# A change to a kernel

A Trainium2 kernel in raw Bass. Each change is traced through the code before it is run; then its result is given, and at the end why.

## The inputs

From the reference program:

~~~python
D_MODEL = 1024
BATCH = 1
SEQ = 512
DEPTH = 4
N_MIXERS = 3
N_NSA = (DEPTH + 2) // 3
N_SGU = (DEPTH + 1) // 3
N_POOL = DEPTH // 3
RMS_EPS = 1e-6
LN_EPS = 1e-5
NEG_INF = -1e30
FORCE_SCORE = 1e9
NSA_HEADS = 16
NSA_KV_GROUPS = 4
NSA_HPG = NSA_HEADS // NSA_KV_GROUPS
NSA_HEAD_DIM = D_MODEL // NSA_HEADS
CMP_BLOCK = 32
CMP_STRIDE = 16
CMP_HIDDEN = 4 * NSA_HEAD_DIM
SEL_BLOCK = 64
SEL_TOPN = 16
WINDOW = 512
NSA_QBLOCK = 64
NSA_IN = NSA_HEADS * NSA_HEAD_DIM + 6 * NSA_KV_GROUPS * NSA_HEAD_DIM + 3 * NSA_HEADS
ROPE_THETA = 500000.0
ROPE_DIM = NSA_HEAD_DIM // 4
SGU_GROUPS = 8
SGU_WIDTH = D_MODEL
SGU_GROUP_DIM = SGU_WIDTH // SGU_GROUPS
SGU_CHUNK = 128
POOL_WINDOWS = (2, 4, 8, 16)
POOL_GROUPS = len(POOL_WINDOWS)
POOL_WIDTH = D_MODEL
POOL_GROUP_DIM = POOL_WIDTH // POOL_GROUPS
FFN_HIDDEN = -(-8 * D_MODEL // (3 * 256)) * 256
kernel_name = 'hybrid_nsa_gmlp_pool_swiglu_trunk'
~~~

The reference program's inputs, by name, type and shape:

~~~text
x: float32 [1, 512, 1024]
positions: int32 [1, 512]
mix_norm: float32 [4, 1024]
ffn_norm: float32 [4, 1024]
final_norm: float32 [1024]
nsa_w_in: float32 [2, 1024, 2608]
nsa_cmp_pos_k: float32 [2, 32, 64]
nsa_cmp_k_w1: float32 [2, 2048, 256]
nsa_cmp_k_w2: float32 [2, 256, 64]
nsa_cmp_pos_v: float32 [2, 32, 64]
nsa_cmp_v_w1: float32 [2, 2048, 256]
nsa_cmp_v_w2: float32 [2, 256, 64]
nsa_w_out: float32 [2, 1024, 1024]
sgu_w_in: float32 [1, 1024, 2048]
sgu_ln_g: float32 [1, 1024]
sgu_ln_b: float32 [1, 1024]
sgu_w_s: float32 [1, 8, 128, 128]
sgu_b_s: float32 [1, 8, 128]
sgu_w_out: float32 [1, 1024, 1024]
pool_w_in: float32 [1, 1024, 1024]
pool_w_grp: float32 [1, 4, 256, 256]
pool_scale: float32 [1, 1024]
pool_w_out: float32 [1, 1024, 1024]
ffn_w_gate_up: float32 [4, 1024, 5632]
ffn_w_down: float32 [4, 2816, 1024]
~~~

## The kernel

This version passes the check below. Parts that the changes do not touch are left out, as marked.

~~~python
from contextlib import ExitStack
import numpy as np
import concourse.bass as bass
from concourse import mybir
F32 = mybir.dt.float32
F32R = mybir.dt.float32r
BF16 = mybir.dt.bfloat16
I32 = mybir.dt.int32
ALU = mybir.AluOpType
ACT = mybir.ActivationFunctionType
AX = mybir.AxisListType
P = 128
S = 512
D = 1024
MT = D // P
TT = S // P
HEADS, GROUPS, DH = 16, 4, 64
NCMP = 32
HIDDEN_TILES = 22
PARTS = (8, 8, 6)
BW = 1024
RING = 4
RAW = 2
AHEAD = RING - 1
KCW = S + 16
POOL_PAD = 16
RMS_EPS, LN_EPS, NEG = 1e-6, 1e-5, -1e30
ROPE_THETA, ROPE_DIM = 500000.0, 16
# ... lines 29 to 31 left out
(KC, VC, KS, KWIN, W1K, W1V, W2, Q, GATE, V, NSA_OUT) = (0, 2, 4, 6, 8, 12, 16, 17, 25, 26, 30)
SGU_V, SGU_WS, SGU_U, SGU_OUT = 0, 8, 9, 17
# ... lines 34 to 38 left out
PAR = {}
# ... lines 40 to 44 left out
PAR_COLS = _at
CON = {"ident": 0, "swap": 128, "causal": 256, "tril": 384, "cmask": 512, "end": 512 + TT * P}
CON_COLS = CON["end"]
class Plan:
    def __init__(self, mixers):
        self.mixers = mixers
        self.mix, self.ffn, self.nsa = [], [], []
        b = a = 0
        for kind, _ in mixers:
# ... lines 54 to 59 left out
        self.blocks = b
# ... lines 61 to 66 left out
        up = self.ffn[l] + sum(2 * n + MT for n in PARTS[:p])
        return up, up + 2 * PARTS[p]
# ... lines 69 to 78 stand in the diff
    out = []
    for i in range(ITEMS):
        n = HEADS_PER_PACK[i % TT]
        out += [(i, 0, 1)] + [(i, r, n) for r in range(1, 9, n)]
# ... lines 83 to 89 stand in the diff
def rank(p):
    return sum(1 for k in range(p + 1) if BY_DVE[k] == BY_DVE[p])
# ... lines 92 to 99 stand in the diff
    with ctx:
        home = {}
# ... lines 102 to 105 left out
        def over(name, shape, base, at):
            return nc.alloc_sbuf_tensor_at(name, shape, F32, offset=home[base] + 4 * at)
        def sem(name):
            return ctx.enter_context(nc.semaphore(name))
        x = sb("x", [P, MT, S], F32)
        xs_hi = sb("xs_hi", [P, MT, S], F32R)
        xs_lo = sb("xs_lo", [P, MT, S], F32R)
        raw = sb("raw", [P, RAW, BW], F32)
        w_hi = sb("w_hi", [P, RING, BW], F32R)
        w_lo = sb("w_lo", [P, RING, BW], F32R)
        hid_hi = sb("hid_hi", [P, MT, S], F32R)
        hid_lo = sb("hid_lo", [P, MT, S], F32R)
        mix_hi = sb("mix_hi", [P, MT, S], F32R)
# ... lines 119 to 124 left out
        work2 = sb("work2", [P, 2, S], F32)
        rope = sb("rope", [P, 2, S], F32)
        sm_hi = sb("sm_hi", [P, GROUPS, 4 * DH], F32R)
        sm_lo = sb("sm_lo", [P, GROUPS, 4 * DH], F32R)
        par = sb("par", [P, PAR_COLS], F32)
        ident = sb("ident", [P, P], F32)
        tril = sb("tril", [P, P], BF16)
        ones = sb("ones", [P, P], F32R)
        swap = sb("swap", [P, P], F32R)
        ident_b = sb("ident_b", [P, P], BF16)
        causal_b = sb("causal_b", [P, P], BF16)
# ... lines 136 to 139 left out
        nmax = sb("nmax", [P, 4, 4], F32)
# ... lines 141 to 148 left out
        bank = [ctx.enter_context(nc.psum_tensor(f"bank{i}", [P, S], F32)) for i in range(4)]
        pair = ctx.enter_context(nc.psum_tensor("bank45", [P, 2, S], F32))
# ... lines 151 to 158 stand in the diff
        vbd = [vstat[:, 0:4 * VW], vstat[:, 4 * VW:8 * VW], vbd2[:, :], vbd3[:, :]]
        key_hi = hid_hi[:, :, :].rearrange("p (r g) t -> p r g t", r=2)
        key_lo = hid_lo[:, :, :].rearrange("p (r g) t -> p r g t", r=2)
# ... lines 162 to 164 left out
        qf = big[:, 0:MT * S].rearrange("p (m t) -> p m t", m=MT)
        sgu_v = big[:, 0:TT * D].rearrange("p (t c) -> p t c", t=TT)
        sq_hi = sm_hi[:, 0:2, :].rearrange("p a b -> p (a b)")
        sq_lo = sm_lo[:, 0:2, :].rearrange("p a b -> p (a b)")
# ... lines 169 to 180 stand in the diff
            return ap.bitcast(F32)
        def tile(t, m):
# ... lines 183 to 187 left out
        raw_full = [sem(f"raw_full{i}") for i in range(RAW)]
        par_full, con_full, pos_full, x_full, bs_full = (sem(n) for n in (
            "par_full", "con_full", "pos_full", "x_full", "bs_full"))
        out_done = sem("out_done")
        w_hi_ready, w_lo_ready = sem("w_hi_ready"), sem("w_lo_ready")
        block_done = sem("block_done")
        taken = sem("taken")
        xs_hi_ready, xs_lo_ready = sem("xs_hi_ready"), sem("xs_lo_ready")
        sq_step = sem("sq_step")
        sq_hi_ready, sq_lo_ready = sem("sq_hi_ready"), sem("sq_lo_ready")
        norm_sum, var_ready, std_ready, norm_step = (sem(n) for n in (
            "norm_sum", "var_ready", "std_ready", "norm_step"))
# ... lines 200 to 204 left out
        rq_hi_ready, rq_lo_ready, swapped, rot_b, rotated = (sem(n) for n in (
# ... lines 206 to 208 left out
        cm_full, cm_hi_ready, cm_lo_ready = sem("cm_full"), sem("cm_hi_ready"), sem("cm_lo_ready")
        ch_full, ch_hi_ready = sem("ch_full"), sem("ch_hi_ready")
        kcmp_hi, vcmp_full = sem("kcmp_hi"), sem("vcmp_full")
        vbd_zero, vbd_ready, val_ones = sem("vbd_zero"), sem("vbd_ready"), sem("val_ones")
        gate_turned, gate_ready, gate_masked = sem("gate_turned"), sem("gate_ready"), sem("gate_masked")
        q_hi_ready, q_lo_ready = sem("q_hi_ready"), sem("q_lo_ready")
        score_ready, max_ready, cmax_ready, prob_ready = (sem(n) for n in (
            "score_ready", "max_ready", "cmax_ready", "prob_ready"))
        prob_t, pt_act, pt_dve, pv_done = sem("prob_t"), sem("pt_act"), sem("pt_dve"), sem("pv_done")
# ... lines 218 to 225 stand in the diff
        pool_step, d_full, d_hi, d_lo, y_hi, y_lo, z_pad = (sem(n) for n in (
            "pool_step", "d_full", "d_hi", "d_lo", "y_hi", "y_lo", "z_pad"))
        y_out = sem("y_out")
        def wait_copied(eng, a, p):
            if p >= 0:
                eng.wait_ge(pt_dve if BY_DVE[p] else pt_act,
                            a * (DVE_PACKS if BY_DVE[p] else ACT_PACKS) + rank(p))
        norm_of_mixer = lambda l: 2 * l
        norm_of_ffn = lambda l: 2 * l + 1
        def wait_past(eng, sem_, value):
            if not (type(value) is int and value <= 0):
                eng.wait_ge(sem_, value)
# ... lines 238 to 299 left out
            def attention(l, a):
                for i in range(ITEMS):
                    e = ITEMS * a + i
                    gp.wait_ge(cs_scaled, e + 1)
                    wait_past(gp, osum_t, e)
                    nc.gpsimd.tensor_tensor(osum, branch[:, 0, :], branch[:, 1, :], ALU.add).then_inc(cs_added, 1)
                    gp.wait_ge(w_scaled, e + 1)
                    gp.wait_ge(cs_added, e + 1)
                    nc.gpsimd.tensor_tensor(osum, osum, branch[:, 2, :], ALU.add).then_inc(osum_ready, 1)
# ... lines 309 to 318 left out
        def _(act):
# ... lines 320 to 327 left out
            def split_after(b, slot):
                split(b + AHEAD, (slot + AHEAD) % RING)
# ... lines 330 to 332 left out
            def sum_split(n):
                act.wait_ge(sq_step, (2 * MT - 1) * (n + 1))
                nc.scalar.activation(sq_hi, work[:, 0, :], ACT.Copy).then_inc(sq_hi_ready, 1)
            def root(n):
                act.wait_ge(var_ready, 2 * (n + 1))
                nc.scalar.activation(rstat[:, :], vstat[:, :], ACT.Sqrt).then_inc(std_ready, 1)
            def out_projection(l):
                n, b0 = norm_of_ffn(l), plan.out_block(l)
                s0 = b0 % RING
                with act.Fori(0, MT // RING) as i:
                    for k in range(RING):
                        split_after(i * RING + (b0 + k), (s0 + k) % RING)
                        xs_high(n, i * RING + k)
# ... lines 346 to 384 left out
            def nsa(l, a):
# ... lines 386 to 451 left out
                for j in range(4):
                    if j == 3:
# ... lines 454 to 532 stand in the diff
                    nc.scalar.activation(mix_hi[:, m, :], tmp[:, 3, :], ACT.Copy).then_inc(mix_hi_ready, 1)
                out_projection(l)
# ... lines 535 to 584 left out
        def _(dve):
# ... lines 586 to 590 left out
            def split_after(b, slot):
                split(b + AHEAD, (slot + AHEAD) % RING)
# ... lines 593 to 597 left out
            def sum_split(n):
                dve.wait_ge(sq_hi_ready, n + 1)
                nc.vector.tensor_tensor(sq_lo, work[:, 0, :], f32(sq_hi), ALU.subtract).then_inc(sq_lo_ready, 1)
# ... lines 601 to 611 left out
            def norm(n):
                dve.wait_ge(norm_sum, n + 1)
                nc.vector.tensor_scalar(vstat[:, 0:S], bank[4][:, :], 1.0 / D, RMS_EPS, ALU.mult, ALU.add
                                        ).then_inc(var_ready, 1)
                nc.vector.tensor_scalar(vstat[:, S:S + 2 * TT], bank[5][:, 0:2 * TT], 1.0 / D, RMS_EPS, ALU.mult,
                                        ALU.add).then_inc(var_ready, 1)
                dve.wait_ge(std_ready, n + 1)
                both = work[:, :, :].rearrange("p a b -> p (a b)")[:, 0:S + 2 * TT]
                rsqrt_steps(vstat[:, :], rstat[:, :], both, norm_step, 5 * n)
# ... lines 621 to 623 left out
            def out_projection(l):
                n, b0 = norm_of_ffn(l), plan.out_block(l)
                s0 = b0 % RING
                with dve.Fori(0, MT // RING) as i:
                    for k in range(RING):
                        b, slot, m = i * RING + (b0 + k), (s0 + k) % RING, i * RING + k
                        split_after(b, slot)
                        add_residual(m, b, slot)
                        dve.wait_ge(taken, b + 1)
                        xs_low(n, m, m + MT * n)
# ... lines 634 to 679 left out
            def nsa(l, a):
# ... lines 681 to 780 left out
                split_after(b, slot)
                dve.wait_ge(block_done, b + 1)
# ... lines 783 to 794 stand in the diff
                                        ).then_inc(gate_masked, 1)
# ... lines 796 to 839 stand in the diff
                    dve.wait_ge(den_step, 4 * (i0 + i) + 2)
                    wait_past(dve, cs_added, i0 + i)
                    nc.vector.tensor_tensor(
                        branch[:, 0:2, :].rearrange("p c (j v) -> p c j v", v=DH), o[:, :, :, 0:DH],
                        d.unsqueeze(3).broadcast_to([P, 2, 4, DH]), ALU.mult).then_inc(cs_scaled, 1)
                def normalize_w(i):
# ... lines 846 to 852 stand in the diff
                    dve.wait_ge(den_step, 4 * (i0 + i) + 4)
                    wait_past(dve, osum_ready, i0 + i)
                    nc.vector.tensor_tensor(
                        branch[:, 2, :].rearrange("p (j v) -> p j v", v=DH), o[:, :, 0:DH],
                        d.unsqueeze(2).broadcast_to([P, 4, DH]), ALU.mult).then_inc(w_scaled, 1)
                def out_low(i):
                    g, t = i // TT, i % TT
                    tiles = (slice(None), slice(2 * g, 2 * g + 2), bass.ts(t, P))
# ... lines 861 to 895 stand in the diff
                split_after(B + SGU_WS, (B + SGU_WS) % RING)
                dve.wait_ge(taken, B + 8)
                for t in range(TT):
                    nc.vector.bn_aggr(mv[:, t, :], bnst[:, t, :, :].rearrange("p a b -> p (a b)")).then_inc(ln_step, 1)
                dve.wait_ge(ln_step, TT)
                nc.vector.tensor_scalar(lstd[:, 0, :], mv[:, :, 1], LN_EPS, None, ALU.add).then_inc(ln_var, 1)
                dve.wait_ge(ln_std, 1)
                rsqrt_steps(lstd[:, 0, :], lstd[:, 1, :], lstd[:, 2, :], ln_step, TT)
# ... lines 904 to 915 stand in the diff
                        out=bias_t[:, bass.ts(g, P)], in0=bank[4 + g // 4][:, bass.ts(g % 4, P)],
                        scalar=col("ln_b", g), in1=bs_t[:, bass.ts(g, P)], op0=ALU.mult, op1=ALU.add
# ... lines 918 to 925 stand in the diff
                    dve.wait_ge(taken, B + SGU_U)
                    nc.vector.scalar_tensor_tensor(
# ... lines 928 to 930 left out
                        op0=ALU.mult, op1=ALU.add).then_inc(sv_ready, 1)
                    dve.wait_ge(sv_ready, m + 1)
# ... lines 933 to 1035 left out
        def _(pe):
            def mm(out_, w, v, start, stop):
                return nc.tensor.matmul(out_, w, v, start=start, stop=stop)
            def mm3(out_, w, v, start, stop):
                mm(out_, w[0], v[0], start, False)
                mm(out_, w[0], v[1], False, False)
                return mm(out_, w[1], v[0], False, stop)
            def wslot(slot, at, n=P):
                return w_hi[:, slot, at:at + n], w_lo[:, slot, at:at + n]
            def open_block(b):
# ... lines 1046 to 1054 stand in the diff
                last.then_inc(block_done, 1)
            xs = lambda k: (xs_hi[:, k, :], xs_lo[:, k, :])
            hid = lambda k: (hid_hi[:, k, :], hid_lo[:, k, :])
            mix = lambda k: (mix_hi[:, k, :], mix_lo[:, k, :])
            def norm(n):
                pe.wait_ge(sq_lo_ready, n + 1)
                if n == 0:
                    pe.wait_ge(ones_ready, 1)
                mm(bank[4][:, :], ones[:, :], sq_hi, True, False)
                mm(bank[4][:, :], ones[:, :], sq_lo, False, True)
                for t in range(TT):
# ... lines 1066 to 1077 stand in the diff
                    up, down = plan.part_block(l, p)
                    s0 = up % RING
                    t0 = HIDDEN_TILES * l + 8 * p
                    first = 0
                    if p == 0:
# ... lines 1083 to 1086 left out
                        first = 1
# ... lines 1088 to 1095 left out
            def swap_rows(rho):
                pe.wait_ge(rq_lo_ready, rho + 1)
                if not (type(rho) is int and rho == 0):
# ... lines 1099 to 1114 stand in the diff
                B = plan.mix[l]
# ... lines 1116 to 1142 left out
                for q in range(2):
                    last = mm3(bank[6][:, 0:DH], (ch_hi[:, 2 + q, :], ch_lo[:, 2 + q, :]),
                               wslot(slot, 2 * P + q * DH, DH), q == 0, q == 1)
                last.then_inc(block_done, 1)
                with pe.Fori(0, 2) as i:
                    for k in range(RING):
                        project(i * RING + (B + Q + k), (B + Q + k) % RING, MT, xs)
                        if k:
                            swap_rows(i * RING + (14 * a + 6 + k - 1))
# ... lines 1152 to 1221 stand in the diff
                    pe.wait_ge(osum_ready, i0 + i + 1)
                    wait_past(pe, o_lo_ready, i0 + i)
# ... lines 1224 to 1266 stand in the diff
                n = norm_of_mixer(l)
# ... lines 1268 to 1302 left out
def _tiles(w, nk=MT):
# ... lines 1304 to 1339 left out
        both = np.stack([gate, lin], axis=1)
# ... lines 1341 to 1350 left out
    def put(name, v, at=0):
# ... lines 1352 to 1365 left out
    half = ROPE_DIM // 2
# ... lines 1367 to 1378 left out
    half = ROPE_DIM // 2
# ... lines 1380 to 1394 left out
    plan = Plan(mixers)
# ... lines 1396 to 1411 left out
~~~

## The check

Each version is built for the chip and then run in the instruction-level simulator with its race detector on. The run must end, and the outputs must be finite and agree with the reference within bounds. A version can fail by a data race, a semaphore race, a deadlock, NaN or inf, wrong values, a read of memory that it has not written, or a refusal by the build. The simulator fills memory that was never written with NaN and refuses most reads of bytes that still belong to an earlier tile. The race detector takes semaphore waits and drains, with what follows from them, as order. Queue order serves between TensorE's matmuls and transposes, except in the row-tile case below; on another engine it does not order a compute instruction's write after an earlier compute instruction's read, whatever the distance. It also counts as data races, when nothing orders them, two engines on one PSUM bank and 32-partition quadrant, reads included; two matmuls from different row tiles of one tiling mode into one bank and quadrant; and two Pool instructions in which different Q7 cores both read or both write the same 16 partitions, the cores being counted from each operand's start partition. A wait on an engine's compute instruction covers its earlier compute instructions. Most reads of SBUF or PSUM bytes last written under another tensor's name are refused, padding included.

## Change 1, to the kernel above

~~~diff
--- before.py
+++ after.py
@@ -69,10 +69,6 @@
     def norm_blocks(self, n):
         return self.out_block(n // 2) if n % 2 else self.part_block(n // 2 - 1, 2)[1]
 ITEMS = GROUPS * TT
-UNITS = 9 * ITEMS
-TURN, MULT = 3, 5
-POST_CS, POST_W, SUM_T, OUT_T = 10, 14, 17, 18
-LAST = 9 * (ITEMS - 1) + OUT_T + 1
 HEADS_PER_PACK = (4, 2, 1, 1)
 VW = DH + 1
 def packs_of_layer():
@@ -83,7 +79,13 @@
     return out
 PACKS = packs_of_layer()
 NPACKS = len(PACKS)
-PACK_OF = {9 * i + r + q: (p, q, q == n - 1) for p, (i, r, n) in enumerate(PACKS) for q in range(n)}
+FIRST = [next(p for p, k in enumerate(PACKS) if k[0] == i) for i in range(ITEMS)]
+LAST_S = [max(p for p, k in enumerate(PACKS) if k[0] == i and k[1] <= 4) for i in range(ITEMS)]
+LAST_W = [max(p for p, k in enumerate(PACKS) if k[0] == i) for i in range(ITEMS)]
+TURN, MULT = 2, 3
+SCALE, SUM_T, OUT_T = MULT + 1, MULT + 3, MULT + 4
+Q_HI = 5
+STEPS = NPACKS + OUT_T
 BY_DVE = [r >= 5 for _, r, _ in PACKS]
 DVE_PACKS = sum(BY_DVE)
 ACT_PACKS = NPACKS - DVE_PACKS
@@ -92,8 +94,8 @@
 def pack_width(p):
     i, r, n = PACKS[p]
     return P if r == 0 else n * P * (i % TT + 1)
-def packs_through(i, r):
-    return PACK_OF[9 * i + r][0] + 1
+def items_at(s, marks, lag):
+    return [i for i in range(ITEMS) if marks[i] + lag == s]
 def build(nc, x_in, positions, stream, params, consts, b_s, out, mixers=MIXERS):
     plan = Plan(mixers)
     ctx = ExitStack()
@@ -151,8 +153,8 @@
         bank += [pair[:, 0, :], pair[:, 1, :]]
         bank += [ctx.enter_context(nc.psum_tensor(f"bank{i}", [P, S], F32)) for i in (6, 7)]
         tmp = tmp_all[:, 0:4 * S].rearrange("p (k t) -> p k t", k=4)
-        q_st = xs_hi[:, 0:4, :]
-        q_by_half = q_st.rearrange("p (jj h) t -> p h jj t", h=2)
+        q_home = [mix_hi[:, 4:8, :], mix_hi[:, 4:8, :], xs_hi[:, 0:4, :], xs_hi[:, 0:4, :]]
+        q_by_half = [q.rearrange("p (jj h) t -> p h jj t", h=2) for q in q_home]
         val = tmp_all[:, :].rearrange("p (t b c) -> p t b c", t=TT, c=VW)
         prob, pt = attn[:, 0:4, :], attn[:, 4:8, :]
         osum = branch[:, 3, :]
@@ -169,12 +171,9 @@
         ch_hi = sm_hi[:, 2:4, :].rearrange("p a (b n) -> p (a b) n", b=2)
         ch_lo = sm_lo[:, 2:4, :].rearrange("p a (b n) -> p (a b) n", b=2)
         vc_f = tmp[:, 3, 0:VW]
-        ws_hi = sm_hi[:, :, :].rearrange("p a b -> p (a b)")
-        ws_lo = sm_lo[:, :, :].rearrange("p a b -> p (a b)")
+        ws = over("ws", [P, 8 * P], "hid_hi", 0)
         bias_t = work[:, :, :].rearrange("p a b -> p (a b)")
         bs_t = work2[:, :, :].rearrange("p a b -> p (a b)")
-        v_hi = hid_hi[:, :, :].rearrange("p m t -> p (m t)").rearrange("p (t c) -> p t c", t=TT)
-        v_lo = hid_lo[:, :, :].rearrange("p m t -> p (m t)").rearrange("p (t c) -> p t c", t=TT)
         con = big[:, 0:CON_COLS]
         rrow, rcol = rstat[:, 0:S], rstat[:, S:S + 2 * TT].rearrange("p (t c) -> p t c", c=2)
         def f32(ap):
@@ -218,8 +217,8 @@
         den_step, cs_scaled, w_scaled, cs_added, osum_ready = (sem(n) for n in (
             "den_step", "cs_scaled", "w_scaled", "cs_added", "osum_ready"))
         osum_t, o_hi_ready, o_lo_ready = sem("osum_t"), sem("o_hi_ready"), sem("o_lo_ready")
-        v_gelu, ln_step, ln_var, ln_std, vn_ready, vn_hi, vn_lo = (sem(n) for n in (
-            "v_gelu", "ln_step", "ln_var", "ln_std", "vn_ready", "vn_hi", "vn_lo"))
+        v_gelu, ln_step, ln_var, ln_std, vn_ready, row_sums = (sem(n) for n in (
+            "v_gelu", "ln_step", "ln_var", "ln_std", "vn_ready", "row_sums"))
         ws_masked, bias_ready, u_gelu, mixed, sv_ready, mix_full, mix_hi_ready, mix_lo_ready = (
             sem(n) for n in ("ws_masked", "bias_ready", "u_gelu", "mixed", "sv_ready", "mix_full",
                              "mix_hi_ready", "mix_lo_ready"))
@@ -454,79 +453,79 @@
                         act.wait_ge(gate_turned, a + 1)
                         for t in range(TT):
                             nc.scalar.activation(gates[:, t, :, :].rearrange("p a b -> p (a b)"),
-                                                 bank[6][:, P * t:P * t + 3 * HEADS], ACT.Sigmoid,
+                                                 bank[(B + V) % RING][:, P * t:P * t + 3 * HEADS], ACT.Sigmoid,
                                                  scale=rcol[:, t, 0:1]).then_inc(gate_ready, 1)
                     split_after(B + V + j, (B + V + j) % RING)
-                act.wait_ge(block_done, B + V + 4)
+                    if j >= 2:
+                        queries_high(a, 2 * (j - 2))
+                        queries_high(a, 2 * (j - 2) + 1)
                 attention(l, a)
                 out_projection(l)
+            def queries_high(a, i):
+                g, t = i // TT, i % TT
+                for h in range(2):
+                    nc.scalar.activation(q_by_half[g][64 * h:64 * h + 64, h, :, bass.ts(t, P)],
+                                         qf[64 * h:64 * h + 64, 2 * g:2 * g + 2, bass.ts(t, P)],
+                                         ACT.Copy, scale=DH ** -0.5).then_inc(q_hi_ready, 1)
             def attention(l, a):
-                u0, i0 = UNITS * a, ITEMS * a
-                def queries_high(i):
-                    g, t = i // TT, i % TT
-                    for h in range(2):
-                        nc.scalar.activation(q_by_half[64 * h:64 * h + 64, h, :, bass.ts(t, P)],
-                                             qf[64 * h:64 * h + 64, 2 * g:2 * g + 2, bass.ts(t, P)],
-                                             ACT.Copy, scale=DH ** -0.5).then_inc(q_hi_ready, 1)
-                def copy_pack(x):
-                    p, _, whole = PACK_OF[x]
-                    if whole and not BY_DVE[p]:
-                        act.wait_ge(prob_t, u0 + x + 1)
-                        wait_past(act, pv_done, NPACKS * a + p - 3)
+                p0, i0 = NPACKS * a, ITEMS * a
+                def copy_pack(p):
+                    if not BY_DVE[p]:
                         w = pack_width(p)
+                        act.wait_ge(prob_t, p0 + p + 1)
+                        wait_past(act, pv_done, p0 + p - 3)
                         nc.scalar.activation(pt[:, p % 4, 0:w], bank[2 + p % 2][:, 0:w], ACT.Copy
                                              ).then_inc(pt_act, 1)
-                def exponents(s):
-                    act.wait_ge(max_ready, u0 + s + 1)
-                    if s % 9 == 0:
-                        nc.scalar.activation(prob[:, s % 4, 0:P], prob[:, s % 4, 0:P], ACT.Exp).then_inc(prob_ready, 1)
+                def exponents(p):
+                    i, r, n = PACKS[p]
+                    act.wait_ge(max_ready, p0 + p + 1)
+                    if r == 0:
+                        nc.scalar.activation(prob[:, p % 4, 0:P], prob[:, p % 4, 0:P], ACT.Exp).then_inc(prob_ready, 1)
                     else:
-                        w = P * (s // 9 % TT + 1)
-                        wait_past(act, prob_t, u0 + s - 3)
-                        nc.scalar.activation(prob[:, s % 4, 0:w], bank[s % 2][:, 0:w], ACT.Exp,
-                                             bias=nmax[:, s % 4, 0:1]).then_inc(prob_ready, 1)
+                        w = P * (i % TT + 1)
+                        wait_past(act, prob_t, p0 + p - 3)
+                        for j in range(n):
+                            last = nc.scalar.activation(prob[:, p % 4, bass.ts(j, w)], bank[p % 2][:, bass.ts(j, w)],
+                                                        ACT.Exp, bias=nmax[:, p % 4, j:j + 1])
+                        last.then_inc(prob_ready, 1)
                 def out_high(i):
                     g, t = i // TT, i % TT
                     act.wait_ge(osum_t, i0 + i + 1)
                     nc.scalar.activation(mix_hi[:, 2 * g:2 * g + 2, bass.ts(t, P)],
                                          bank[7][:, 0:2 * P].rearrange("p (m q) -> p m q", m=2), ACT.Copy
                                          ).then_inc(o_hi_ready, 1)
-                queries_high(0)
-                for s in range(LAST):
-                    if 0 <= s - TURN < UNITS:
+                for s in range(STEPS):
+                    if 0 <= s - TURN < NPACKS:
                         copy_pack(s - TURN)
-                    if s < UNITS:
+                    if s < NPACKS:
                         exponents(s)
-                        if s % 9 == 5 and s // 9 + 1 < ITEMS:
-                            queries_high(s // 9 + 1)
-                    if s >= OUT_T and (s - OUT_T) % 9 == 0:
-                        out_high((s - OUT_T) // 9)
+                    for i in items_at(s, FIRST, -Q_HI):
+                        if i >= TT:
+                            queries_high(a, i)
+                    for i in items_at(s, LAST_W, OUT_T):
+                        out_high(i)
             def sgu(l):
-                B = plan.mix[l]
-                sum_split(norm_of_mixer(l))
+                B, n = plan.mix[l], norm_of_mixer(l)
+                sum_split(n)
                 for half in range(2):
                     for j in range(4):
                         b = B + 4 * half + j
+                        if half == 0 and j == 2:
+                            root(n)
+                            act.dma_start(bs_t, b_s.partition_broadcast(P)).then_inc(bs_full, 16)
                         split_after(b, b % RING)
-                        if half == 0 and j == 0:
-                            root(norm_of_mixer(l))
-                            act.dma_start(bs_t, b_s.partition_broadcast(P)).then_inc(bs_full, 16)
-                            act.wait_ge(norm_step, 5 * (norm_of_mixer(l) + 1))
+                    if half == 0:
+                        act.wait_ge(norm_step, 5 * (n + 1))
                     act.wait_ge(block_done, B + 4 * half + 4)
                     for t in range(TT):
-                        nc.scalar.activation(sgu_v[:, t, bass.ts(half, S)], bank[(B + t) % RING][:, :],
+                        src = bank[4 + t] if half else bank[(B + t) % RING]
+                        nc.scalar.activation(sgu_v[:, t, bass.ts(half, S)], src[:, :],
                                              ACT.Gelu_apprx_tanh, scale=rcol[:, t, 0:1]).then_inc(v_gelu, 1)
                 split_after(B + SGU_WS, (B + SGU_WS) % RING)
                 act.wait_ge(ln_var, 1)
                 nc.scalar.activation(lstd[:, 1, :], lstd[:, 0, :], ACT.Sqrt).then_inc(ln_std, 1)
-                for t in range(TT):
-                    act.wait_ge(vn_ready, t + 1)
-                    nc.scalar.activation(v_hi[:, t, :], sgu_v[:, t, :], ACT.Copy).then_inc(vn_hi, 1)
-                    if t < 3:
-                        split_after(B + SGU_U + t, (B + SGU_U + t) % RING)
                 for m in range(MT):
-                    if m + 3 < MT:
-                        split_after(B + SGU_U + m + 3, (B + SGU_U + m + 3) % RING)
+                    split_after(B + SGU_U + m, (B + SGU_U + m) % RING)
                     act.wait_ge(taken, B + SGU_U + m + 1)
                     nc.scalar.activation(tmp[:, 1, :], tmp[:, 0, :], ACT.Gelu_apprx_tanh).then_inc(u_gelu, 1)
                     act.wait_ge(mix_full, m + 1)
@@ -783,12 +782,15 @@
                 nc.vector.tensor_copy(work2[:, 0, :], bank[slot][:, :]).then_inc(taken, 1)
                 for j in range(4):
                     split_after(B + V + j, (B + V + j) % RING)
+                    if j >= 2:
+                        queries_low(a, 2 * (j - 2))
+                        queries_low(a, 2 * (j - 2) + 1)
                 dve.wait_ge(vbd_ready, 16 * (a + 1))
                 nc.vector.memset(val[:, :, :, DH:VW], 1.0).then_inc(val_ones, 1)
                 dve.wait_ge(block_done, B + V + 4)
                 for t in range(TT):
                     nc.vector.tensor_scalar(val[:, t, :, 0:DH],
-                                            bank[(B + V + t) % RING][:, :].rearrange("p (b c) -> p b c", c=DH),
+                                            bank[4 + t][:, :].rearrange("p (b c) -> p b c", c=DH),
                                             rcol[:, t, 0:1], None, ALU.mult).then_inc(taken, 1)
                 dve.wait_ge(gate_ready, 4 * (a + 1))
                 nc.vector.tensor_scalar(gates[:, 0, 0, :], gates[:, 0, 0, :], col("anyvalid", 0), None, ALU.mult
@@ -796,44 +798,45 @@
                 dve.wait_ge(gate_masked, a + 1)
                 attention(l, a)
                 out_projection(l)
+            def queries_low(a, i):
+                g, t = i // TT, i % TT
+                for h in range(2):
+                    dve.wait_ge(q_hi_ready, 2 * (ITEMS * a + i) + h + 1)
+                    nc.vector.scalar_tensor_tensor(
+                        out=q_by_half[g][64 - 64 * h:128 - 64 * h, h, :, bass.ts(t, P)],
+                        in0=qf[64 * h:64 * h + 64, 2 * g:2 * g + 2, bass.ts(t, P)], scalar=DH ** -0.5,
+                        in1=f32(q_by_half[g][64 * h:64 * h + 64, h, :, bass.ts(t, P)]), op0=ALU.mult,
+                        op1=ALU.subtract).then_inc(q_lo_ready, 1)
             def attention(l, a):
-                u0, i0 = UNITS * a, ITEMS * a
-                def queries_low(i):
-                    g, t = i // TT, i % TT
-                    for h in range(2):
-                        dve.wait_ge(q_hi_ready, 2 * (i0 + i) + h + 1)
-                        nc.vector.scalar_tensor_tensor(
-                            out=q_by_half[64 - 64 * h:128 - 64 * h, h, :, bass.ts(t, P)],
-                            in0=qf[64 * h:64 * h + 64, 2 * g:2 * g + 2, bass.ts(t, P)], scalar=DH ** -0.5,
-                            in1=f32(q_by_half[64 * h:64 * h + 64, h, :, bass.ts(t, P)]), op0=ALU.mult,
-                            op1=ALU.subtract).then_inc(q_lo_ready, 1)
-                def maximum(s):
-                    dve.wait_ge(score_ready, u0 + s + 1)
-                    if s % 9 == 0:
-                        sc = bank[s % 2][:, 0:P].rearrange("p (j n) -> p j n", j=4)
-                        nc.vector.tensor_reduce(nmax[:, s % 4, :], sc, AX.X, ALU.max, negate=True
+                p0, i0 = NPACKS * a, ITEMS * a
+                def maximum(p):
+                    i, r, n = PACKS[p]
+                    dve.wait_ge(score_ready, p0 + p + 1)
+                    if r == 0:
+                        sc = bank[p % 2][:, 0:P].rearrange("p (j n) -> p j n", j=4)
+                        nc.vector.tensor_reduce(nmax[:, p % 4, :], sc, AX.X, ALU.max, negate=True
                                                 ).then_inc(cmax_ready, 1)
-                        dve.wait_ge(cmax_ready, i0 + s // 9 + 1)
-                        wait_past(dve, prob_t, u0 + s - 3)
+                        dve.wait_ge(cmax_ready, i0 + i + 1)
+                        wait_past(dve, prob_t, p0 + p - 3)
                         nc.vector.tensor_tensor(
-                            prob[:, s % 4, 0:P].rearrange("p (j n) -> p j n", j=4), sc,
-                            nmax[:, s % 4, :].unsqueeze(2).broadcast_to([P, 4, NCMP]), ALU.add
+                            prob[:, p % 4, 0:P].rearrange("p (j n) -> p j n", j=4), sc,
+                            nmax[:, p % 4, :].unsqueeze(2).broadcast_to([P, 4, NCMP]), ALU.add
                         ).then_inc(max_ready, 1)
                     else:
-                        nc.vector.tensor_reduce(nmax[:, s % 4, 0:1], bank[s % 2][:, 0:P * (s // 9 % TT + 1)], AX.X,
+                        sc = bank[p % 2][:, 0:pack_width(p)]
+                        nc.vector.tensor_reduce(nmax[:, p % 4, 0:n], sc.rearrange("p (j w) -> p j w", j=n), AX.X,
                                                 ALU.max, negate=True).then_inc(max_ready, 1)
-                def copy_pack(x):
-                    p, _, whole = PACK_OF[x]
-                    if whole and BY_DVE[p]:
-                        dve.wait_ge(prob_t, u0 + x + 1)
-                        wait_past(dve, pv_done, NPACKS * a + p - 3)
+                def copy_pack(p):
+                    if BY_DVE[p]:
                         w = pack_width(p)
+                        dve.wait_ge(prob_t, p0 + p + 1)
+                        wait_past(dve, pv_done, p0 + p - 3)
                         nc.vector.tensor_copy(pt[:, p % 4, 0:w], bank[2 + p % 2][:, 0:w]).then_inc(pt_dve, 1)
                 def normalize_cs(i):
                     g, t = i // TT, i % TT
                     d = rden[:, 0:2, :]
                     o = pair[:, :, 0:4 * VW].rearrange("p c (j v) -> p c j v", v=VW)
-                    dve.wait_ge(pv_done, NPACKS * a + packs_through(i, 4))
+                    dve.wait_ge(pv_done, p0 + LAST_S[i] + 1)
                     nc.vector.reciprocal(d, o[:, :, :, DH]).then_inc(den_step, 1)
                     dve.wait_ge(den_step, 4 * (i0 + i) + 1)
                     nc.vector.tensor_tensor(d, d, gates[:, t, 0:2, 4 * g:4 * g + 4], ALU.mult).then_inc(den_step, 1)
@@ -846,7 +849,7 @@
                     g, t = i // TT, i % TT
                     d = rden[:, 2, :]
                     o = bank[6][:, 0:4 * VW].rearrange("p (j v) -> p j v", v=VW)
-                    dve.wait_ge(pv_done, NPACKS * a + packs_through(i, 8))
+                    dve.wait_ge(pv_done, p0 + LAST_W[i] + 1)
                     nc.vector.reciprocal(d, o[:, :, DH]).then_inc(den_step, 1)
                     dve.wait_ge(den_step, 4 * (i0 + i) + 3)
                     nc.vector.tensor_tensor(d, d, gates[:, t, 2, 4 * g:4 * g + 4], ALU.mult).then_inc(den_step, 1)
@@ -861,35 +864,39 @@
                     dve.wait_ge(o_hi_ready, i0 + i + 1)
                     nc.vector.tensor_tensor(mix_lo[tiles], bank[7][:, 0:2 * P].rearrange("p (m q) -> p m q", m=2),
                                             f32(mix_hi[tiles]), ALU.subtract).then_inc(o_lo_ready, 1)
-                queries_low(0)
-                for s in range(LAST):
-                    if s < UNITS:
+                for s in range(STEPS):
+                    if s < NPACKS:
                         maximum(s)
-                    if 0 <= s - TURN < UNITS:
+                    if 0 <= s - TURN < NPACKS:
                         copy_pack(s - TURN)
-                    if s < UNITS and s % 9 == 5 and s // 9 + 1 < ITEMS:
-                        queries_low(s // 9 + 1)
-                    for at, work_of in ((POST_CS, normalize_cs), (POST_W, normalize_w), (OUT_T, out_low)):
-                        if s >= at and (s - at) % 9 == 0 and (s - at) // 9 < ITEMS:
-                            work_of((s - at) // 9)
+                    for i in items_at(s, FIRST, 1 - Q_HI):
+                        if i >= TT:
+                            queries_low(a, i)
+                    for i in items_at(s, LAST_S, SCALE):
+                        normalize_cs(i)
+                    for i in items_at(s, LAST_W, SCALE):
+                        normalize_w(i)
+                    for i in items_at(s, LAST_W, OUT_T):
+                        out_low(i)
             def sgu(l):
-                B = plan.mix[l]
-                sum_split(norm_of_mixer(l))
+                B, n = plan.mix[l], norm_of_mixer(l)
+                def mask_weights():
+                    b = B + SGU_WS
+                    low = tril[:, :].unsqueeze(1).broadcast_to([P, 8, P])
+                    dve.wait_ge(w_hi_ready, b + 1)
+                    nc.vector.tensor_tensor(ws[:, :].rearrange("p (g t) -> p g t", g=8),
+                                            raw[:, b % RAW, :].rearrange("p (g t) -> p g t", g=8), low, ALU.mult
+                                            ).then_inc(w_lo_ready, 1)
+                sum_split(n)
                 for half in range(2):
                     for j in range(4):
                         b = B + 4 * half + j
-                        split_after(b, b % RING)
-                        if half == 0 and j == 0:
-                            norm(norm_of_mixer(l))
-                    if half:
-                        slot = (B + SGU_WS) % RING
-                        low = tril[:, :].unsqueeze(1).broadcast_to([P, 8, P])
-                        dve.wait_ge(w_lo_ready, B + SGU_WS + 1)
-                        for dst, src in ((ws_hi, w_hi), (ws_lo, w_lo)):
-                            nc.vector.tensor_tensor(
-                                dst.rearrange("p (g t) -> p g t", g=8),
-                                f32(src[:, slot, :]).rearrange("p (g t) -> p g t", g=8), low, ALU.mult
-                            ).then_inc(ws_masked, 1)
+                        if half == 0 and j == 2:
+                            norm(n)
+                        if b + AHEAD == B + SGU_WS:
+                            mask_weights()
+                        else:
+                            split_after(b, b % RING)
                     for t in range(TT):
                         dve.wait_ge(v_gelu, 4 * half + t + 1)
                         nc.vector.bn_stats(bnst[:, t, half, :], sgu_v[:, t, bass.ts(half, S)]).then_inc(taken, 1)
@@ -904,12 +911,7 @@
                 for t in range(TT):
                     nc.vector.tensor_scalar(sgu_v[:, t, :], sgu_v[:, t, :], mv[:, t, 0:1], lstd[:, 1, t:t + 1],
                                             ALU.subtract, ALU.mult).then_inc(vn_ready, 1)
-                    dve.wait_ge(vn_hi, t + 1)
-                    nc.vector.tensor_tensor(v_lo[:, t, :], sgu_v[:, t, :], f32(v_hi[:, t, :]), ALU.subtract
-                                            ).then_inc(vn_lo, 1)
-                    if t < 3:
-                        split_after(B + SGU_U + t, (B + SGU_U + t) % RING)
-                dve.wait_ge(block_done, B + SGU_WS + 1)
+                dve.wait_ge(row_sums, 1)
                 dve.wait_ge(bs_full, 16)
                 for g in range(8):
                     nc.vector.scalar_tensor_tensor(
@@ -918,8 +920,7 @@
                     ).then_inc(bias_ready if g < 7 else taken, 1)
                 for m in range(MT):
                     b = B + SGU_U + m
-                    if m + 3 < MT:
-                        split_after(b + 3, (b + 3) % RING)
+                    split_after(b, b % RING)
                     dve.wait_ge(block_done, b + 1)
                     nc.vector.tensor_tensor(tmp[:, 0, :], bank[b % RING][:, :], rrow, ALU.mult).then_inc(taken, 1)
                     dve.wait_ge(mixed, m + 1)
@@ -1046,9 +1047,14 @@
                 pe.wait_ge(w_lo_ready, b + 1)
                 if not (type(b) is int and b < RING):
                     pe.wait_ge(taken, b - RING + 1)
-            def project(b, slot, nk, mov, ready=None):
-                open_block(b)
+            def project(b, slot, nk, mov, ready=None, opened=False, before=None):
+                if opened:
+                    pe.wait_ge(w_lo_ready, b + 1)
+                else:
+                    open_block(b)
                 for k in range(nk):
+                    if before is not None:
+                        before(k)
                     if ready is not None:
                         pe.wait_ge(ready[0], ready[1] + k + 1)
                     last = mm3(bank[slot][:, :], wslot(slot, k * P), mov(k), k == 0, k == nk - 1)
@@ -1066,12 +1072,15 @@
                     mm(bank[5][:, 2 * t:2 * t + 2], sq_hi[:, bass.ts(t, P)], ones[:, 0:2], True, False)
                     last = mm(bank[5][:, 2 * t:2 * t + 2], sq_lo[:, bass.ts(t, P)], ones[:, 0:2], False, True)
                 last.then_inc(norm_sum, 1)
-            def out_projection(l, ready=None):
+            def out_projection(l, ready=None, before=None):
                 b0 = plan.out_block(l)
                 s0 = b0 % RING
-                with pe.Fori(0, MT // RING) as i:
+                for k in range(RING):
+                    project(b0 + k, (s0 + k) % RING, MT, mix, ready if k == 0 else None,
+                            before=before if k == 0 else None)
+                with pe.Fori(1, MT // RING) as i:
                     for k in range(RING):
-                        project(i * RING + (b0 + k), (s0 + k) % RING, MT, mix, ready if k == 0 else None)
+                        project(i * RING + (b0 + k), (s0 + k) % RING, MT, mix)
             def ffn(l):
                 n = norm_of_ffn(l)
                 for p, tiles in enumerate(PARTS):
@@ -1099,16 +1108,17 @@
                     pe.wait_ge(rot_b, rho)
                 mm(bank[5][:, :], swap[:, :], sq_hi, True, False)
                 mm(bank[5][:, :], swap[:, :], sq_lo, False, True).then_inc(swapped, 1)
-            def values(b0, banks, free, amid=None):
-                pe.wait_ge(taken, free)
+            def values(b0, banks, amid=None, ready=None, spare=0):
                 for j in range(4):
                     pe.wait_ge(w_lo_ready, b0 + j + 1)
                     for kk in range(2):
                         k = 2 * j + kk
+                        if ready is not None:
+                            pe.wait_ge(xs_lo_ready, ready + k + 1)
                         for t in range(TT):
                             x_t = (xs_hi[:, k, bass.ts(t, P)], xs_lo[:, k, bass.ts(t, P)])
                             last = mm3(bank[banks[t]][:, :], x_t, wslot((b0 + j) % RING, kk * S, S), k == 0, k == 7)
-                    last.then_inc(block_done, 1)
+                    last.then_inc(block_done, 1 + spare * (j == 3))
                     if j == 1 and amid is not None:
                         amid()
             def nsa(l, a):
@@ -1152,70 +1162,65 @@
                     swap_rows(i * RING + (14 * a + 6 + RING - 1))
                 project(B + GATE, (B + GATE) % RING, MT, xs)
                 def turn_gates():
+                    pe.wait_ge(taken, B + V)
                     for t in range(TT):
-                        last = nc.tensor.transpose(bank[6][:, bass.ts(t, P)], work2[:, 0, bass.ts(t, P)], ident[:, :])
+                        last = nc.tensor.transpose(bank[(B + V) % RING][:, bass.ts(t, P)],
+                                                   work2[:, 0, bass.ts(t, P)], ident[:, :])
                     last.then_inc(gate_turned, 1)
-                values(B + V, [(B + V + t) % RING for t in range(TT)], B + V, turn_gates)
-                attention(l, a)
-                pe.wait_ge(o_lo_ready, ITEMS * (a + 1))
-                out_projection(l)
+                pe.wait_ge(taken, B + GATE)
+                values(B + V, range(4, 8), turn_gates)
+                out_projection(l, before=attention(l, a))
             def attention(l, a):
-                u0, i0 = UNITS * a, ITEMS * a
-                pe.wait_ge(taken, plan.mix[l] + NSA_OUT)
+                p0, i0 = NPACKS * a, ITEMS * a
+                pe.wait_ge(gate_ready, TT * (a + 1))
                 pe.wait_ge(key_hi_ready, 16 * (a + 1))
                 pe.wait_ge(key_lo_ready, 16 * (a + 1))
-                pe.wait_ge(val_ones, a + 1)
                 pe.wait_ge(vbd_ready, 16 * (a + 1))
-                def scores(s):
-                    i, r = s // 9, s % 9
+                def scores(p):
+                    i, first, n = PACKS[p]
                     g, t = i // TT, i % TT
-                    dst = bank[s % 2]
-                    wait_past(pe, prob_ready, u0 + s - 1)
-                    if r == 0:
+                    dst = bank[p % 2]
+                    wait_past(pe, prob_ready, p0 + p - 1)
+                    if first == 0:
                         pe.wait_ge(q_lo_ready, 2 * (i0 + i + 1))
                         mm(dst[:, 0:P], ident_b[:, :], cmask_b[:, t, :], True, False)
                         for j in range(4):
-                            q = q_st[:, j, bass.ts(t, P)]
+                            q = q_home[g][:, j, bass.ts(t, P)]
                             mm(dst[:, bass.ts(j, NCMP)], q, kc_hi[:, bass.ts(g, NCMP)], False, False)
                             last = mm(dst[:, bass.ts(j, NCMP)], q, kc_lo[:, bass.ts(g, NCMP)], False, j == 3)
                     else:
-                        br, j = (r - 1) // 4, (r - 1) % 4
-                        q = q_st[:, j, bass.ts(t, P)]
                         w = P * (t + 1)
-                        mm(dst[:, 0:w], q, key_hi[:, br, g, 0:w], True, False)
-                        mm(dst[:, 0:w], q, key_lo[:, br, g, 0:w], False, False)
-                        last = mm(dst[:, bass.ts(t, P)], ident_b[:, :], causal_b[:, :], False, True)
+                        for k in range(n):
+                            br, j = (first + k - 1) // 4, (first + k - 1) % 4
+                            q = q_home[g][:, j, bass.ts(t, P)]
+                            mm(dst[:, bass.ts(k, w)], q, key_hi[:, br, g, 0:w], True, False)
+                            mm(dst[:, bass.ts(k, w)], q, key_lo[:, br, g, 0:w], False, False)
+                            last = mm(dst[:, bass.ts(k * (t + 1) + t, P)], ident_b[:, :], causal_b[:, :], False, True)
                     last.then_inc(score_ready, 1)
-                def turn(x):
-                    p, place, _ = PACK_OF[x]
-                    blocks = 1 if x % 9 == 0 else x // 9 % TT + 1
-                    pe.wait_ge(prob_ready, u0 + x + 1)
-                    if place == 0:
-                        wait_copied(pe, a, p - 2)
-                    for kb in range(blocks):
-                        last = nc.tensor.transpose(bank[2 + p % 2][:, bass.ts(place * blocks + kb, P)],
-                                                   prob[:, x % 4, bass.ts(kb, P)], ident[:, :])
+                def turn(p):
+                    pe.wait_ge(prob_ready, p0 + p + 1)
+                    wait_copied(pe, a, p - 2)
+                    for k in range(pack_width(p) // P):
+                        last = nc.tensor.transpose(bank[2 + p % 2][:, bass.ts(k, P)], prob[:, p % 4, bass.ts(k, P)],
+                                                   ident[:, :])
                     last.then_inc(prob_t, 1)
-                def products(x):
-                    p, _, whole = PACK_OF[x]
-                    if not whole:
-                        return
+                def products(p):
                     i, first, n = PACKS[p]
                     g, t = i // TT, i % TT
                     wait_copied(pe, a, p)
                     if first == 0:
+                        if i == 0:
+                            pe.wait_ge(taken, plan.mix[l] + NSA_OUT)
+                            pe.wait_ge(val_ones, a + 1)
                         wait_past(pe, cs_scaled, i0 + i)
                         last = mm(bank[4][:, 0:4 * VW], pt[:, p % 4, 0:P], vbd[g], True, True)
                     else:
-                        if first == 1:
-                            wait_past(pe, cs_scaled, i0 + i)
                         if first == 5:
                             wait_past(pe, w_scaled, i0 + i)
-                        for r in range(first, first + n):
-                            br, j = (r - 1) // 4, (r - 1) % 4
+                        for k in range(n):
+                            br, j = (first + k - 1) // 4, (first + k - 1) % 4
                             for kb in range(t + 1):
-                                last = mm(bank[5 + br][:, bass.ts(j, VW)],
-                                          pt[:, p % 4, bass.ts((r - first) * (t + 1) + kb, P)],
+                                last = mm(bank[5 + br][:, bass.ts(j, VW)], pt[:, p % 4, bass.ts(k * (t + 1) + kb, P)],
                                           val[:, kb, g + GROUPS * br, :], kb == 0, kb == t)
                     last.then_inc(pv_done, 1)
                 def turn_out(i):
@@ -1224,43 +1229,58 @@
                     for m in range(2):
                         last = nc.tensor.transpose(bank[7][:, bass.ts(m, P)], osum[:, bass.ts(m, P)], ident[:, :])
                     last.then_inc(osum_t, 1)
-                for s in range(LAST):
-                    if s < UNITS:
+                for s in range(NPACKS + SUM_T):
+                    if s < NPACKS:
                         scores(s)
-                    if 0 <= s - TURN < UNITS:
+                    if 0 <= s - TURN < NPACKS:
                         turn(s - TURN)
-                    if 0 <= s - MULT < UNITS:
+                    if 0 <= s - MULT < NPACKS:
                         products(s - MULT)
-                    if s >= SUM_T and (s - SUM_T) % 9 == 0 and (s - SUM_T) // 9 < ITEMS:
-                        turn_out((s - SUM_T) // 9)
+                    for i in items_at(s, LAST_W, SUM_T):
+                        if i < ITEMS - 1:
+                            turn_out(i)
+                def last_out(k):
+                    if k == 0:
+                        pe.wait_ge(o_lo_ready, i0 + ITEMS - TT)
+                    if k == 6:
+                        turn_out(ITEMS - 1)
+                        pe.wait_ge(o_lo_ready, i0 + ITEMS)
+                return last_out
             def sgu(l):
-                B = plan.mix[l]
-                n = norm_of_mixer(l)
-                for k in range(MT):
-                    pe.wait_ge(xs_lo_ready, MT * n + k + 1)
-                norm(n)
-                for half in range(2):
-                    values(B + 4 * half, [(B + t) % RING for t in range(TT)], B + 4 * half)
-                b = B + SGU_WS
-                pe.wait_ge(ws_masked, 2)
+                B, n = plan.mix[l], norm_of_mixer(l)
+                pe.wait_ge(taken, B)
+                values(B, [(B + t) % RING for t in range(TT)], lambda: norm(n), MT * n)
+                pe.wait_ge(var_ready, 2 * (n + 1))
+                values(B + 4, range(4, 8), spare=1)
+                def unit(m):
+                    b = B + SGU_U + m
+                    if m < RING:
+                        pe.wait_ge(v_gelu, 4)
+                        project(b, b % RING, MT, xs, opened=True)
+                    else:
+                        project(b, b % RING, MT, xs)
+                def mixing(q):
+                    if q == 0:
+                        pe.wait_ge(vn_ready, TT)
+                        pe.wait_ge(v_gelu, 8)
+                    if q >= 2:
+                        pe.wait_ge(sv_ready, q - 1)
+                    for t in range(TT):
+                        last = mm(bank[6 + q % 2][:, bass.ts(t, P)], sgu_v[:, t, bass.ts(q, P)],
+                                  ws[:, bass.ts(q, P)], True, True)
+                    last.then_inc(mixed, 1)
+                unit(0)
+                pe.wait_ge(w_lo_ready, B + SGU_WS + 1)
+                pe.wait_ge(v_gelu, 6)
                 for h in range(2):
-                    mm(bank[4 + h][:, :], ones[:, :], ws_hi[:, bass.ts(h, S)], True, False)
-                    last = mm(bank[4 + h][:, :], ones[:, :], ws_lo[:, bass.ts(h, S)], False, True)
-                last.then_inc(block_done, 1)
-                for m in range(MT + 3):
-                    if m >= 3:
-                        q = m - 3
-                        if q == 0:
-                            pe.wait_ge(vn_lo, TT)
-                        if q >= 2:
-                            pe.wait_ge(sv_ready, q - 1)
-                        for t in range(TT):
-                            last = mm3(bank[6 + q % 2][:, bass.ts(t, P)],
-                                       (v_hi[:, t, bass.ts(q, P)], v_lo[:, t, bass.ts(q, P)]),
-                                       (ws_hi[:, bass.ts(q, P)], ws_lo[:, bass.ts(q, P)]), True, True)
-                        last.then_inc(mixed, 1)
-                    if m < MT:
-                        project(B + SGU_U + m, (B + SGU_U + m) % RING, MT, xs)
+                    last = mm(bank[4 + h][:, :], f32(ones[:, :]), ws[:, bass.ts(h, S)], True, True)
+                last.then_inc(row_sums, 1)
+                done = 0
+                for m, upto in ((1, 0), (2, 1), (3, 3), (4, 5), (5, 6), (6, 7), (7, 8)):
+                    unit(m)
+                    for q in range(done, upto):
+                        mixing(q)
+                    done = upto
                 out_projection(l, (mix_lo_ready, 0))
             def pool(l):
                 B = plan.mix[l]
~~~

### Trace

1. Inventory, in diff order.
- Constants: `UNITS`, `PACK_OF` and `LAST` go. `FIRST`, `LAST_S`, `LAST_W`, `items_at`, `TURN, MULT = 2, 3`, `SCALE` 4, `SUM_T` 6, `OUT_T` 7, `Q_HI` 5 and `STEPS` come.
- Queries: `q_home` is `mix_hi[:,4:8]` for groups 0 and 1, `xs_hi[:,0:4]` for groups 2 and 3.
- `ws` is F32 over `hid_hi`; `v_hi/v_lo/ws_hi/ws_lo` go; semaphore `row_sums` comes.
- ACT: gates read `bank[(B+V)%RING]`, `queries_high` is hoisted, attention runs by pack, sgu reads banks 4-7 in half 1.
- DVE: `val` reads banks 4-7, attention runs by pack, `mask_weights` reads `raw`, sgu order changes.
- PE: `project` gains `opened` and `before`, `out_projection` peels four blocks, `values` gains `ready` and `spare`, attention and sgu are reordered.

2. Pack counts. Items t=0,1,2,3 have 3, 5, 9 and 9 packs, so 26 a group and `NPACKS` 104. `FIRST` begins 0, 3, 8, 17, 26. Widths are 4·128, 2·256, 384 and 512, all at most one 512-column bank and one `prob` row. No overrun.

3. Several heads per score bank: does a second `True` start spoil the first? Each head's three matmuls finish before the next head starts. The Trainium skill's PSUM page says `first_mm` clears bits, not data, so head 0's sums remain. The causal add goes to block `k*(t+1)+t`, inside head k. Values hold.

4. Score and probability rings. `scores(p)` waits `prob_ready` p-1, so pack p-2's exponent is done and bank p%2 has been read. `maximum(p)` waits `score_ready` p+1; through it `nmax[:, p%4]` is past exponent p-4. The `prob` writers wait `prob_t` p-3, meaning packs through p-4 are turned. `turn(p)` waits copy p-2, and a copy waits `pv_done` p-3, so `pt[p%4]` is free. The first trips skip non-positive waits by `wait_past`.

5. Could these stall? At step s PE scores s, turns s-2, multiplies s-3. ACT's `copy_pack(s-2)` needs `turn(s-2)`, which needs exponent s-2 and copy s-4, both earlier. Item 0: `LAST_S` 1, DVE normalises at step 5, and PE needs it for pack 3 at step 6. Group boundary: `LAST_W[3]`=25, `normalize_w` at 29, while item 4's first window pack is 28, multiplied at 31. `turn_out(4)` at 34 needs `out_low(3)` from DVE step 32. At the end, `LAST_W[15]`=103 and `out_low` runs at 110, below `STEPS` 111. No cycle.

6. The dropped `cs_scaled` wait at `first == 1`: `products` of the `first == 0` pack waits it and comes earlier in PE order, so bank 5 is also covered. `rden[:, 0:2]` reuse is ordered through `cs_scaled` to PE to `pv_done`, and `rden[:, 2]` reuse through `w_scaled` to PE to `pv_done`.

7. Query homes. Item 4 is written by ACT at step 21 after `max_ready` 22; item 0's scores ended at pack 2. Item 7 overwrites item 3's columns after pack 25: `FIRST[7]`=43, step 38. Item 8's output writes `mix_hi[:,4:6]` at t=0 after `osum_t` 9, long past item 4's scores. `xs_hi[:,0:4]` is first overwritten in attention, after `score_ready`, which follows every V product. These orders hold.

8. Early `queries_high` at j=2: is `qf` ready? The preceding `split_after` must reuse the slot of block V+1, whose PE work followed `pe.wait_ge(taken, B + GATE)`. Items 0 to 3 read only tiles 0 and 1, rotated before tile 7 is taken. Items from 4 on run in attention, after PE's `taken` B+V. The split wait and the rotation lines are left out, but this fits them.

9. Gates go to bank (B+V)%4 after `taken` B+V; ACT reads them and PE attention waits `gate_ready` 4(a+1) before scoring. V values in banks 4-7 are read by DVE; the first product waits `taken` B+30 and `val_ones`. Bank 7's first `turn_out` follows.

10. Bank 5 at V's start. The last `swap_rows` puts its product in bank 5, and V's t=1 matmul overwrites it after only `taken` B+25. Formerly those matmuls went to banks 0-3 after `taken` B+26. If the last query tile increments `taken` before its rotation reads bank 5, this is a race; if the increment follows that read, it is ordered. The DVE lines 681 to 780 are left out. `swap_rows` has its own `rot_b` wait, which makes this the most doubtful spot, yet a wait on exactly the last query's `taken` would be needed only for such a bank. It stays open.

11. Peeled output block. At k=0 the wait is `o_lo_ready` i0+12, covering mix tiles 0-5. At k=6 `turn_out(15)` runs, then all 16 are awaited. Its target bank 0-3 is free, since every exponent and copy was awaited. Its weights come from splits up to B+32 issued before attention, so DVE and ACT can finish item 15. `Fori(1, 2)` handles blocks 4-7.

12. SGU weights. `mask_weights` runs at b=B+5, after `v_gelu` 4, so the old `hid_hi` readers are done. It waits `w_hi_ready`, as the low split does, and reads the loaded `raw`. It writes all 1024 columns under the name `ws`. Its `w_lo_ready` is block B+8's, and `spare=1` supplies B+8's `block_done`, giving B+9. Matmuls use F32 with F32: `sgu_v`, `ws` and `f32(ones)`. A single product per region with start and stop true is complete.

13. SGU banks. `norm` writes banks 4 and 5 after V block 1; PE waits `var_ready` 2(n+1) before half 1 writes 4-7. Units 0-3 wait `v_gelu` 4, row sums wait 6 (banks 4, 5 read), mixing waits 8 (banks 6, 7 read). DVE bias waits `row_sums`.

14. SGU progress. Unit 0 and 1 weights split at b=B+6 and B+7, unit 2 at split_after(B+8), unit 3 at DVE m=0 after the bias. Unit 4 needs `taken` B+10, which DVE reaches at m=0, and split B+13, at m=1. `mixing(4)` needs `sv_ready` 3, whose m=2 needs `mixed` 3, given after unit 3. `mixing(7)` needs 6, and m=5 needs `mixed` 6. ACT's `root` at j=2 and DVE's `norm` at j=2 both follow PE's `norm` after two blocks. It proceeds.

15. Weighing. No printed line shows a fault. The riskiest new access is V's first write to bank 5, closed by `pe.wait_ge(taken, B + GATE)` only if the unseen rotation reads before that increment. A pass is forecast, with a data race on bank 5 as the main alternative.

Verdict before the run: it passes the check (chance of passing: 69 in 100).

### Result

The version failed with a data race.

~~~text
PsumBankConflict: PSUM bank conflict (core 0): PE WRITE(bank45) and the earlier DVE READ(bank45) both use PSUM bank 5, partitions 0-31, and nothing orders them: the earlier instruction is DVE instruction #148 and engine PE is only synchronized with DVE instructions through #147.
Prior Instruction I-4862 : DVE TensorTensor wait:S[swapped]>=R[DVE_tmp_4838] out=[dt.float32@work2_set+512:[[1024, 128], [1, 512]]] in=[dt.float32@bank45_set+512:[[1024, 128], [1, 512]], dt.float32@work_set+512:[[1024, 128], [1, 512]]] op=AluOpType.mult  update:S[rot_b]++1
Current Instruction I-10302 :  PE Matmult out=[dt.float32@bank45_set+512:[[1024, 128], [1, 512]]] in=[dt.float32r@w_hi_set+2048:[[4096, 128], [1, 512]], dt.float32r@xs_hi_set+128:[[4096, 128], [1, 128]]] start_tensor_calc=True stop_tensor_calc=False tile_size=(128, 128) tile_position=(0, 0) 
~~~

## Trying a fix

Step 10's open question is this fault: DVE #148 (I-4862) reads bank 5 and raises `rot_b`; PE's I-10302 writes that bank, synchronized only through #147. The last `swap_rows` index is 14a+13, so V must await `rot_b` 14(a+1), beside `taken` B+GATE.

~~~diff
--- before.py
+++ after.py
@@ -1169,4 +1169,5 @@
                     last.then_inc(gate_turned, 1)
                 pe.wait_ge(taken, B + GATE)
+                pe.wait_ge(rot_b, 14 * (a + 1))
                 values(B + V, range(4, 8), turn_gates)
                 out_projection(l, before=attention(l, a))
~~~

The awaited count is the increment of the very read in the message, and earlier DVE reads of banks 4 to 7 come with it. PE has already issued the last swap and the gate projection, so the rotation should finish without V. The formula follows `swap_rows`' indices in both NSA layers. What remains is a second fault hidden in the early queries, the attention ring or the SGU part, none of which this run is known to have reached. Chance of passing: 77 in 100.

The patched version passed the check.

The run confirms that waiting for `rot_b` 14(a+1) gives V the missing order and that no second fault hid behind it; the patched version was not run on a chip. It cures the fault and keeps V in banks 4 to 7. It gives up the overlap of V's first matmuls with the last rotation. The retained `taken` wait is likely implied by the new one, a point that rests on left-out DVE lines. The count of one `rot_b` increment a rotation rests on them too; the printed support for it is the `rot_b` wait in `swap_rows`, and the run agrees.

## Why change 1 failed

A wait inside each `swap_rows` call covers only earlier rotations. Before the change V used banks 0-3, and bank 5 was next written in attention, after `pe.wait_ge(taken, plan.mix[l] + NSA_OUT)`, a later DVE increment.

The Trainium skill's PSUM page makes such a collision a real hardware error, with wrong reads possible. A chip is thus exposed, though the gate projection's 24 matmuls may make an overlap rare (not run).

The trace in hindsight. Step 10 found the right bank and the right pair, then left the question open, and step 15 forecast a pass. It treated the place of the read relative to `taken` as unknown. The printed code hints at it, though the line that increments `taken` is left out: `swap_rows` begins with `pe.wait_ge(rq_lo_ready, rho + 1)`, so its input likely comes from a tile already copied out of its project bank, while the DVE read of bank 5 comes only after `swapped`. Release of that project bank says nothing about the later read.

Step 10 also noted the helper's `rot_b` wait without counting it. Since it waits for rho, the last call (index 13 within the layer) covers only the layer's first thirteen rotations, and no further `swap_rows` of the layer follows before V to cover the fourteenth. Writing 14(a+1) beside the V wait would have shown the gap.

The pack counts in step 2 and the schedule in step 5 stand.

To carry over. When a change moves a PSUM output to a bank that a pipelined helper also uses, find the helper's last use and wait for the increment of its last reader, or for one that is ordered after that read. A wait placed at the start of each call covers only the earlier calls, and the release of another bank counts only where it is ordered after that read.
